# A change to a kernel

A Trainium2 kernel in raw Bass. Each change is traced through the code before it is run; then its result is given, and at the end why.

## The inputs

From the reference program:

~~~python
D_MODEL = 1024
BATCH = 1
SEQ = 512
DEPTH = 1
DEC_BATCH = 8
DEC_SEQ = 8
PAST_LEN = 2048
PAGE_SIZE = 128
D_MIX = D_MODEL
A_HEADS = 4
A_DK = 128
A_DV = 128
A_WIDTH = A_HEADS * A_DV
B_HEADS = 8
B_DH = 64
B_WIDTH = B_HEADS * B_DH
IDX_HEADS = 16
IDX_DIM = 64
TOPK_MAX = 256
ROPE_THETA = 500000.0
B_ROT = B_DH // 4
IDX_ROT = IDX_DIM // 4
HGRN_CHUNK = 64
Q_BLOCK = 128
LN_EPS = 1e-5
ALPHA = (2.0 * DEPTH) ** 0.25
BETA = (8.0 * DEPTH) ** -0.25
IN_WIDTHS = (A_HEADS * A_DK, A_HEADS * A_DK, A_WIDTH, A_WIDTH,
             B_WIDTH, B_WIDTH, B_WIDTH, B_WIDTH,
             IDX_HEADS * IDX_DIM, IDX_DIM, IDX_HEADS)
IN_OFFSETS = tuple(sum(IN_WIDTHS[: i + 1]) for i in range(len(IN_WIDTHS) - 1))
D_IN = sum(IN_WIDTHS)
kernel_name = "hymba_hgrn2_dsa_deepnorm_step"
_drawn_inputs = setup_inputs
def setup_inputs(seed: int = 0) -> dict:
    key = jax.random.key(seed)
    ks = jax.random.split(key, 16)
    n_pages = PAST_LEN // PAGE_SIZE
    n_used = DEC_BATCH * n_pages
    n_pool = (n_used * 5) // 4
    f32 = jnp.float32
    nrm = lambda k, shape, s: s * jax.random.normal(k, shape, f32)
    page_table = jax.random.permutation(ks[0], n_pool)[:n_used].reshape(DEC_BATCH, n_pages).astype(jnp.int32)
    return {
        "x_prompt": nrm(ks[1], (BATCH, SEQ, D_MODEL), 1.0),
        "x_sample": nrm(ks[2], (DEC_BATCH, DEC_SEQ, D_MODEL), 1.0),
        "cache_k": nrm(ks[3], (n_pool, DEPTH, PAGE_SIZE, B_HEADS, B_DH), 1.0),
        "cache_v": nrm(ks[4], (n_pool, DEPTH, PAGE_SIZE, B_HEADS, B_DH), 1.0),
        "cache_kidx": nrm(ks[5], (n_pool, DEPTH, PAGE_SIZE, IDX_DIM), 1.0),
        "state_hgrn": nrm(ks[6], (DEPTH, DEC_BATCH, A_HEADS, A_DK, A_DV), 0.5),
        "page_table": page_table,
        "w_in": nrm(ks[7], (DEPTH, D_MODEL, D_IN), D_MODEL ** -0.5),
        "hgrn_lb_logits": nrm(ks[8], (DEPTH + 1, A_HEADS * A_DK), 0.5),
        "hgrn_norm_g": 1.0 + nrm(ks[9], (DEPTH, A_DV), 0.02),
        "idx_norm_g": 1.0 + nrm(ks[10], (DEPTH, IDX_DIM), 0.02),
        "idx_norm_b": nrm(ks[11], (DEPTH, IDX_DIM), 0.02),
        "w_out": nrm(ks[12], (DEPTH, D_MIX, D_MODEL), BETA * D_MIX ** -0.5),
        "ln_g": 1.0 + nrm(ks[13], (DEPTH, D_MODEL), 0.02),
        "ln_b": nrm(ks[14], (DEPTH, D_MODEL), 0.02),
    }
def setup_inputs(seed=0):
    import zlib
    import numpy as np
    out = dict(_drawn_inputs(seed))
    spreads = {}
    factors = {'cache_k': 3.409,
     'cache_v': 2.709,
     'cache_kidx': 2.885,
     'hgrn_norm_g': 23.886,
     'idx_norm_b': 2.765,
     'ln_g': 7.447,
     'ln_b': 7.844}
    for name, (base, spread) in spreads.items():
        noise = np.random.default_rng([zlib.crc32(name.encode()), seed]).standard_normal(out[name].shape)
        drawn = base * np.exp(spread * noise) if base else spread * noise
        out[name] = __import__('jax').numpy.asarray(drawn.astype(out[name].dtype))
    for name, factor in factors.items():
        out[name] = (out[name] * factor).astype(out[name].dtype)
    return out
~~~

## The kernel

This version passes the check below. Parts that the changes do not touch are left out, as marked.

~~~python
from contextlib import ExitStack
import numpy as np
import concourse.bass as bass
from concourse import mybir
ALU = mybir.AluOpType
ACT = mybir.ActivationFunctionType
F32 = mybir.dt.float32
BF16 = mybir.dt.bfloat16
I32 = mybir.dt.int32
U8 = mybir.dt.uint8
AX = mybir.AxisListType
P = 128
D = 1024
SEQ = 512
NSEQ, NNEW = 8, 8
NS = NSEQ * NNEW
TOK = SEQ + NS
NT = SEQ // P
KC = D // P
HA = 4
HB, DH = 8, 64
HI = 16
PAGE, NPG = 128, 16
PAST = PAGE * NPG
W2 = HB * DH
LS = PAST + NS
# ... lines 27 to 31 left out
ROT = 8
# ... lines 33 to 35 left out
CH = 64
# ... lines 37 to 39 left out
def shape_constants():
    c = {}
    c["ident"] = np.eye(P, dtype=np.float32)
    half = ROT
# ... lines 44 to 60 left out
    pick = np.zeros((NS, NSEQ, 4, 32), np.float32)
    for s in range(NSEQ):
        for qq in range(NNEW):
            for hh in range(2):
                pick[s * NNEW + qq, s, :, hh * NNEW + qq] = 1
    c["pick"] = pick.reshape(NS, NSEQ * P)
    c["sameq"] = (np.arange(P)[:, None] % NNEW == np.arange(NS)[None, :] % NNEW).astype(np.float32)
    lv = np.zeros((P, len(LEVELS), CH), np.float32)
    s, t = np.arange(P)[:, None] % CH, np.arange(CH)[None, :]
# ... lines 70 to 76 stand in the diff
    c["ofseq"] = (np.arange(NS)[:, None] // NNEW == np.arange(NSEQ)[None, :]).astype(np.float32)
    return c
class Tally:
    def __init__(self, eng, sem, n=0):
        self.eng, self.sem, self.n = eng, sem, n
    def add(self, ins):
        ins.then_inc(self.sem, 1)
        self.n = self.n + 1
    def wait(self):
        self.eng.wait_ge(self.sem, self.n)
    def link(self, ins):
        self.add(ins)
        self.wait()
def hybrid_step(nc, x_prompt, x_sample, cache_k, cache_v, cache_kidx, state_hgrn, page_table,
# ... lines 91 to 94 left out
    w_rows = w_in[0].rearrange("(c p) n -> p c n", p=P)
# ... lines 96 to 98 left out
    with ExitStack() as ctx:
        def sb(name, shape, dt=F32):
            return ctx.enter_context(nc.sbuf_tensor(name, shape, dt))
        def sem(name):
            return ctx.enter_context(nc.semaphore(name))
        def sems(name, n):
            return [sem(f"{name}{i}") for i in range(n)]
        ident = sb("ident", [P, P])
        rope = sb("rope", [P, NT + 1, 2 * ROT])
        tri = sb("tri", [P, 3, P])
        own = sb("own", [NS, 3, NS])
        pick = sb("pick", [NS, NSEQ * P], BF16)
        sameq = sb("sameq", [P, NS])
# ... lines 112 to 118 stand in the diff
        late = sb("late", [P, 2 * 4 * TOK + (NT + 1) * W2 + PW])
        kT = late[:, 0:4 * TOK].rearrange("p (c n) -> p c n", c=4)
        qT = late[:, 4 * TOK:8 * TOK].rearrange("p (c n) -> p c n", c=4)
        gB = late[:, 8 * TOK:8 * TOK + (NT + 1) * W2].rearrange("p (t n) -> p t n", n=W2)
# ... lines 123 to 125 left out
        bias_s = sb("bias_s", [NS, LS], BF16)
        small = sb("small", [P, 192])
        gn = sb("gn", [P, P])
        wbuf = sb("wbuf", [P, 2, KC, 512])
        ARENA = 25600
        arena = sb("arena", [P, ARENA])
        at = [0]
        def carve(n):
            a = at[0]
            at[0] += n
            assert at[0] <= ARENA, at[0]
            return arena[:, a:a + n]
        psum = ctx.enter_context(nc.psum_tensor("banks", [P, 8, 512], F32))
# ... lines 139 to 141 left out
        q_tok = qi_tok[:, :, W2:D]
# ... lines 143 to 162 left out
        SCORES = at[0]
# ... lines 164 to 180 left out
        w_got = sems("w_got", 2)
# ... lines 182 to 184 left out
        roped = sem("roped")
# ... lines 186 to 190 left out
        bias_ok, sp_ok = sem("bias_ok"), sem("sp_ok")
# ... lines 192 to 197 left out
        prel, prelu, pacc, weighed = sem("prel"), sem("prelu"), sem("pacc"), sem("weighed")
# ... lines 199 to 201 left out
        halves_out = [0]
        ROWS = [P] * NT + [NS]
# ... lines 204 to 210 stand in the diff
        PB = 3
        RB = 3
# ... lines 213 to 220 left out
        SLOT = {x: n for n, x in enumerate(ORDER)}
        FIRST_TILE = {g: [x for x in ORDER if x[0] == g][0] for g in range(1, GB_)}
        LAST_TILE = {g: [x for x in ORDER if x[0] == g][-1] for g in range(1, GB_)}
        ROPED_QI = 1 + 1 + NT - QT0
        ROPED_Q = {t: ROPED_QI + NT + 1 + (SLOT[5, t] - SLOT[5, NT]) + 1 for t in range(NT + 1)}
# ... lines 226 to 230 left out
        aF = carve(8 * TOK).rearrange("p (c n) -> p c n", c=8)
        aT = carve((NT + 1) * D).rearrange("p (t n) -> p t n", n=D)
        osb = carve(NSEQ * P).rearrange("p (s n) -> p s n", n=P)
# ... lines 234 to 267 stand in the diff
        NG = 4 * NSEQ
        FEATURES = [4, 5, 6, 7, 0, 1, 2, 3]
        BY_TOKEN = {g: [(g, t, h) for t in range(NT) for h in range(2)] + [(g, NT, 0)] for g in (GB_, IA_)}
        UNITS = (BY_TOKEN[GB_][2:] + [("f", i, h) for i in FEATURES[:4] for h in range(2)] + BY_TOKEN[IA_]
                 + [("f", i, h) for i in FEATURES[4:] for h in range(2)])
        assert len(UNITS) == NG
        FILLS = ([(GB_, t) for t in range(NT + 1)] + [("f", i, h) for i in FEATURES[:4] for h in range(2)]
                 + [(IA_, t) for t in range(NT + 1)] + [("f", i, h) for i in FEATURES[4:] for h in range(2)]
                 + [(GA_, t) for t in range(NT + 1)])
# ... lines 277 to 287 stand in the diff
        at[0] = KEEP2
        xr = [carve(D) for _ in range(2)]
        assert at[0] <= LOADED
# ... lines 291 to 388 left out
        def load_w(e, g):
            c0, w = GROUPS[g]
            e.dma_start(wbuf[:, WB[g], :, 0:w], w_rows[:, :, c0:c0 + w]).then_inc(w_got[WB[g]], 16)
        with nc.Block() as block:
            @block.sync
            def _(sp):
# ... lines 395 to 398 left out
                sp.dma_start(gki[:, 0, :], idx_norm_g.partition_broadcast(P)).then_inc(ki_par_in, 16)
                sp.dma_start(gki[:, 1, :], idx_norm_b.partition_broadcast(P)).then_inc(ki_par_in, 16)
                sp.dma_start(rope[:], c_rope).then_inc(ki_par_in, 16)
                for dst, src in ((sameq, c_sameq), (own, c_own), (pick_f, c_pick), (tri, c_tri)):
                    sp.dma_start(dst[:], src).then_inc(const_in, 16)
                for a in range(2):
                    for h in range(HA):
                        sp.dma_start(lbl[:, a, h:h + 1], hgrn_lb_logits[a, h * P:(h + 1) * P].unsqueeze(1)).then_inc(lb_in, 16)
# ... lines 407 to 416 stand in the diff
                sp.dma_start(seqcols, c_seqcols).then_inc(par_in, 16)
                sp.wait_ge(o_ok, NSEQ)
                def load_x(t):
                    sp.dma_start(xr[t % 2][0:ROWS[t]], xp_rows[t] if t < NT else xs_rows).then_inc(xr_in[t % 2], 16)
                load_x(0)
                load_x(1)
                sp.wait_ge(fill, len(FILLS))
                for c in range(2):
                    sp.dma_start(wo[c], wo_rows[:, 4 * c:4 * c + 4]).then_inc(wo_in, 16)
                sp.wait_ge(ke_ok, len(UPDATES))
# ... lines 427 to 472 left out
            def _(pe):
# ... lines 474 to 539 left out
                def combine(s):
                    pe.wait_ge(relu_ok, 4 * s + 4)
                    for k in range(4):
                        mm = pe.matmul(psum[32 * k:32 * k + 32, CB + s // 4, :], w_seq[:, s, :],
                                       relu_s[s % 2][:, k * 512:(k + 1) * 512], start=(s % 4 == 0), stop=(s % 4 == 3),
                                       skip_group_check=True)
# ... lines 546 to 556 left out
                for s in range(NSEQ):
                    mm = pe.matmul(psum[:, TB, s * NNEW:(s + 1) * NNEW], qis[0:DH, s].rearrange("p h q -> p (h q)"),
                                   kiT[0:DH, SEQ + s * NNEW:SEQ + (s + 1) * NNEW], start=True, stop=True,
                                   skip_group_check=True)
# ... lines 561 to 564 left out
                def turn_queries(g, t):
# ... lines 566 to 568 left out
                    for job in query_jobs(t):
                        if job >= 2:
                            pe.wait_ge(qi_tr_ev, job - 1)
                        for c in range(4):
                            c0 = (4 * (job % 2) + c) * P
# ... lines 574 to 584 left out
                def turn(x, bank):
                    n = TURN_NO[x]
                    src, t = (k_tok, q_tok)[x[0] == "q"], x[1]
# ... lines 588 to 600 left out
                        turn(x, RB)
                pe.wait_ge(relu_ok, 4 * NSEQ)
# ... lines 603 to 631 stand in the diff
                    if s:
                        pe.wait_ge(o_ok, s)
# ... lines 634 to 648 stand in the diff
                    pe.wait_ge(p_ev, q_no(n) + 1)
                    pe.wait_ge(v_in[n % 2], 64 * (n // 2) + 64)
                    if g == 0 and s:
                        pe.wait_ge(o_ok, s)
# ... lines 653 to 664 stand in the diff
                    for j in range(4):
                        mm = pe.matmul(psum[32 * j:32 * j + 16, MB, M_O], pT_n[:, 32 * j:32 * j + 16],
                                       v_tok[:, NT, j * P:(j + 1) * P], start=True, stop=True, skip_group_check=True)
                    mm.then_inc(pv, 1)
                def feature_half(i, half, chunks):
                    n, m = FILL_NO["f", i, half], FEATURES.index(i)
                    if chunks[0] == 0:
                        pe.wait_ge(wf_in[m % 2], 16 * (m // 2) + 16)
# ... lines 673 to 678 left out
                def token_tile(g, t, chunks, bank=FB, free=None):
                    n = FILL_NO[g, t]
                    if chunks[0] == 0:
                        pe.wait_ge(w_got[WB[g]], 16 * WCOUNT[g])
                        pe.wait_ge(fill_ev, n if free is None else free)
                    split = 2 if t == NT else 1
                    for c in chunks:
                        for a in range(split):
                            mm = pe.matmul(psum[a * NS:a * NS + ROWS[t], bank, 0:512 // split],
                                           xT[:, c, t * P:t * P + ROWS[t]],
                                           wbuf[:, WB[g], c, a * 512 // split:(a + 1) * 512 // split],
                                           start=(c == 0), stop=(c == KC - 1), skip_group_check=(split == 2))
                    if chunks[-1] == KC - 1:
                        mm.then_inc(fill, 1)
                def unit(n, part):
                    kind, i, h = UNITS[n]
                    if kind == "f":
                        feature_half(i, h, range(4 * part, 4 * part + 4))
                    elif i == NT:
                        token_tile(kind, i, range(4 * part, 4 * part + 4))
                    else:
                        token_tile(kind, i, range(4 * h + 2 * part, 4 * h + 2 * part + 2))
                everything = range(KC)
                pe.wait_ge(proj_ev, max(n for n in range(len(ORDER)) if n % PB == FB) + 1)
                token_tile(GB_, 0, everything)
                pe.wait_ge(prelu, 3 * HI)
                for t in range(NT):
                    turn(("q", t), SB0 + 1 + t)
                pe.wait_ge(proj_ev, len(ORDER))
                pe.wait_ge(bias_ok, 1)
# ... lines 709 to 733 stand in the diff
                            pe.wait_ge(tr2_act, 8)
# ... lines 735 to 742 stand in the diff
                    if n >= 2:
                        pe.wait_ge(lv_ev, n - 1)
                    if n == 0:
                        pe.wait_ge(fill_ev, FILL_NO[GA_, 1] + 1)
# ... lines 747 to 754 left out
                    for h in range(HA):
                        for a in range(2 if c < NT else 1):
                            c0 = c * P + a * CH
                            mm = pe.matmul(psum[a * CH:(a + 1) * CH, 1 + n % 2, h * CH:(h + 1) * CH], kk[:, h, c0:c0 + CH],
                                           qq[:, h, c0:c0 + CH], start=True, stop=True, skip_group_check=True)
                    mm.then_inc(lv, 1)
                def prompt_logits(a):
# ... lines 762 to 768 stand in the diff
                    r = DH * (h % 2)
                    pe.matmul(psum[:, 3 + a % 2, 0:(b + 1) * P], qT[r:r + DH, h // 2, b * P:(b + 1) * P],
                              kT[r:r + DH, h // 2, 0:(b + 1) * P], start=True, stop=True).then_inc(lg, 1)
# ... lines 772 to 788 left out
                def turn_back(n, piece, r, width):
                    if n >= 2:
                        pe.wait_ge(turned_ev, n - 1)
                    for c in range(4):
                        src = piece(c)
# ... lines 794 to 984 left out
            def _(act):
# ... lines 986 to 1060 left out
                def load_wf(n):
                    act.dma_start(w_f[n % 2], w_rows[:, :, FEATURES[n] * P:(FEATURES[n] + 1) * P]).then_inc(wf_in[n % 2], 16)
# ... lines 1063 to 1068 left out
                def filled(x, bank=FB):
                    n = FILL_NO[x]
                    act.wait_ge(fill, n + 1)
                    if x[0] == "f":
                        _, i, h = x
# ... lines 1074 to 1077 left out
                    if t < NT:
                        nc.scalar.copy(dest[:, t, :], psum[:, bank, :]).then_inc(fill_ev, 1)
                        return
                    for a in range(2):
                        ins = nc.scalar.copy(dest[0:NS, t, a * 256:(a + 1) * 256], psum[a * NS:a * NS + NS, bank, 0:256])
                        if a == 0:
                            ins.then_inc(act_own, 1)
                    halves_out[0] += 1
                    act.wait_ge(act_own, halves_out[0])
                    ins.then_inc(fill_ev, 1)
# ... lines 1088 to 1105 stand in the diff
                        act.wait_ge(p_tr, 5 * s)
                    else:
                        act.wait_ge(banks_ok, 4)
                    nc.scalar.activation(probs_n[:, 0:NS], psum[:, MB, M_S], ACT.Exp, bias=nmx[s % 2][:, 4:5],
                                         accum_out=sums[s % 2][:, 4:5]).then_inc(ex, 1)
                    act.wait_ge(nm_ok, s + 1)
                    nc.scalar.activation(cexp[s % 2], nmx[s % 2], ACT.Exp, bias=nmax[s % 2], scale=-1.0).then_inc(c_ok, 1)
# ... lines 1113 to 1137 stand in the diff
                filled((GA_, 0), 0)
                nc.scalar.activation(qa, qa, ACT.Silu).then_inc(q_ok, 1)
                nc.scalar.activation(gB[:, 0:NT], gB[:, 0:NT], ACT.Silu).then_inc(gb_ok, 1)
# ... lines 1141 to 1151 left out
                def probs_out(a):
                    act.wait_ge(ltr, a + 1)
                    if a >= 2:
                        act.wait_ge(lpv, a - 1)
                    w = (JOB_BLOCK(a) + 1) * P
                    nc.scalar.copy(prT[a % 2][:, 0:w], psum[:, 5 + a % 2, 0:w]).then_inc(ltr_ev, 1)
# ... lines 1158 to 1180 left out
                def squares(t):
# ... lines 1182 to 1184 left out
                    for h in range(HA):
                        w = slice(h * P, (h + 1) * P)
                        nc.scalar.activation(sq[0:ROWS[t], w], oa[0:ROWS[t], t, w], ACT.Square,
                                             accum_out=ss[0:ROWS[t], t * HA + h:t * HA + h + 1]).then_inc(ss_ok, 1)
# ... lines 1189 to 1222 left out
            def _(dve):
# ... lines 1224 to 1255 left out
                for a, op in ((0, ALU.mult), (1, ALU.add)):
                    ins = nc.vector.tensor_tensor(kin, kin, gki[:, a, :].unsqueeze(1).to_broadcast([P, NT + 1, DH]), op)
# ... lines 1258 to 1262 left out
                def both(cols, view):
                    for h in range(2):
                        ins = nc.vector.tensor_copy(cols(h), view)
# ... lines 1266 to 1297 left out
                nc.vector.tensor_tensor(S[:, PAST:], S[:, PAST:], own[:, 1, :], ALU.add).then_inc(topk, 1)
                dve.wait_ge(lb_in, 2 * HA * 16)
                me.link(nc.vector.tensor_tensor(lb, lbl[:, 0], lbl[:, 1], ALU.max))
                nc.vector.tensor_tensor(lbt, lbl, lb.unsqueeze(1).to_broadcast([P, 2, HA]), ALU.subtract).then_inc(lb_ok, 1)
# ... lines 1302 to 1305 left out
                    nc.vector.match_replace(S, best[0:NS, 0, :], S, TAKEN).then_inc(topk, 1)
                dve.wait_ge(topk, 2 * (TOPK_S // 8) + 1)
# ... lines 1308 to 1343 stand in the diff
                    me.add(nc.vector.tensor_scalar(cexp[a], cexp[a], rtotal[a], None, ALU.mult))
                def gather_out(s):
                    share = cexp[s % 2]
                    me.wait()
                    dve.wait_ge(v_free, 4 * s + 4)
                    dve.wait_ge(pv, s + 1)
# ... lines 1350 to 1353 left out
                    nc.vector.scalar_tensor_tensor(osb[:, s, :], psum[:, MB, M_O], share[:, 4:5],
                                                   acc, ALU.mult, ALU.add).then_inc(o_ok, 1)
                def lower_bound():
                    dve.wait_ge(lb_ok, 2)
                    me.link(nc.vector.tensor_tensor(lbc, lbt[:, 0], lbt[:, 1], ALU.add))
# ... lines 1359 to 1364 stand in the diff
                    for h in range(2):
                        nc.vector.tensor_copy(
                            qbd_v[DH * h:DH * h + DH, :, :, NNEW * h:NNEW * h + NNEW],
                            qT[DH * h:DH * h + DH, :, SEQ:TOK].rearrange("p j (s q) -> p s j q", s=NSEQ)).then_inc(qbd_ok, 1)
                def rest_of_queries():
                    for t in (2, 3):
                        turned_out(dve, nc.vector.tensor_copy, tr2_dve, ("q", t), SB0 + 1 + t)
                    dve.wait_ge(tr2_dve, 2)
                    nc.vector.memset(psum[:, OB, :], 0.0).then_inc(banks_ok, 1)
                    nc.vector.memset(psum[:, MB, :], 0.0).then_inc(banks_ok, 1)
                    nc.vector.memset(probs_n, 0.0).then_inc(banks_ok, 1)
                    nc.vector.memset(v_tok[NS:P, NT, :], 0.0).then_inc(banks_ok, 1)
                base = 2 * (TOPK_S // 8) + 1
                def strike(k):
                    b, step = k % 3 + 1, k // 3
                    if k == 0:
                        dve.wait_ge(sp_ok, 3)
                    dve.wait_ge(topk, base + max(k - 2, 0))
                    if step % 2 == 0:
# ... lines 1384 to 1414 stand in the diff
                    if more:
                        negmax(n)
# ... lines 1417 to 1421 left out
                def prompt_bias():
                    dve.wait_ge(topk, base + 3 * NG)
# ... lines 1424 to 1435 left out
                def input_key():
                    dve.wait_ge(sig_ok, 2)
                    for h in range(HA):
                        ins = nc.vector.tensor_scalar(ky[:, h], ky[:, h], lbc[:, h:h + 1], None, ALU.mult)
# ... lines 1440 to 1456 left out
                def decay_by(l, c):
                    left, right = chunk_runs(l, c)
                    keys, queries = chunk(kE, l, c)[0], chunk(qE, l, c)[1]
# ... lines 1460 to 1466 left out
                def scores_out(n):
                    l, c = JOBS[n]
                    dve.wait_ge(lv, n + 1)
                    if c < NT:
                        out, mask, src = sc[:, c], levels[:, l], psum[:, 1 + n % 2, 0:HA * CH]
# ... lines 1472 to 1638 left out
            def _(pool):
# ... lines 1640 to 1683 left out
                def weigh(g, t):
                    for m in indexer_jobs(g, t):
                        b, h = m // HI + 1, m % HI
                        src = relu_p[:, m % 4, 0:(b + 1) * P]
# ... lines 1688 to 1699 left out
                for g, view in ((3, v_tok), (4, k_tok), (5, q_tok)):
# ... lines 1701 to 1709 left out
                    if out_p is not None:
                        pool.wait_ge(roped, n)
                        for t in range(NT):
                            store(out_p[0, t, 0].rearrange("p h d -> p (h d)"), view[:, t, :])
                        store(out_s[:, 0].rearrange("s t h d -> (s t) (h d)"), view[0:NS, NT, :])
# ... lines 1715 to 1725 stand in the diff
                pool.wait_ge(par_in, 16)
                pool.wait_ge(qe_ok, len(UPDATES) + 1)
                for h in range(HA):
                    if h == 2:
                        pool.wait_ge(lmax, NA)
                    nc.gpsimd.tensor_tensor(qx[h], seqcols.rearrange("p (s n) -> p s n", s=NSEQ),
                                            qE[:, h, SEQ:TOK].unsqueeze(1).to_broadcast([P, NSEQ, NS]),
                                            ALU.mult).then_inc(qx_ok, 1)
# ... lines 1734 to 1770 left out
    for i, shape in enumerate(_OUTS):
# ... lines 1772 to 1775 left out
~~~

## The check

Each version is built for the chip and then run in the instruction-level simulator with its race detector on. The run must end, and the outputs must be finite and agree with the reference within bounds. A version can fail by a data race, a semaphore race, a deadlock, NaN or inf, wrong values, a read of memory that it has not written, or a refusal by the build. The simulator fills memory that was never written with NaN and refuses most reads of bytes that still belong to an earlier tile.

## Change 1, to the kernel above

~~~diff
--- before.py
+++ after.py
@@ -70,7 +70,8 @@
     for i, b in enumerate(LEVELS):
         lv[:, i] = (s == t) if b == 0 else ((s // (2 * b) == t // (2 * b)) & (s % (2 * b) < b) & (t % (2 * b) >= b))
     p = np.arange(P)[:, None]
-    c["gather"] = np.concatenate([16 * (p // 16 == np.arange(8)[None, :]), p % 16], 1).astype(np.float32)
+    c["gather"] = np.concatenate([16 * (p // 16 == np.arange(8)[None, :]), p % 16,
+                                  p // NNEW % 2 == np.arange(2)[None, :]], 1).astype(np.float32)
     c["levels"] = lv.reshape(P, len(LEVELS) * CH)
     c["seqcols"] = np.broadcast_to(np.repeat(np.eye(NSEQ, dtype=np.float32), NNEW, 1).reshape(1, -1),
                                    (P, NSEQ * NS)).copy()
@@ -112,7 +113,7 @@
         runs = sb("runs", [P, HA * (TOK // NNEW + 2 * (SEQ // 16))])
         ofseq = sb("ofseq", [NS, NSEQ])
         gki = sb("gki", [P, 2, DH])
-        gather = sb("gather", [P, 9])
+        gather = sb("gather", [P, 11])
         rows = sb("rows", [P, NSEQ * 2], I32)
         pages = sb("pages", [1, NSEQ * NPG], I32)
         xT = sb("xT", [P, KC, TOK])
@@ -204,7 +205,7 @@
         GROUPS = [(G_KI, 80), (G_QI, 512), (G_QI + 512, 512), (G_VB, 512), (G_KB, 512), (G_QB, 512), (G_GB, 512),
                   (G_IA, 512), (G_GA, 512)]
         WB = (0, 1, 0, 1, 0, 1, 0, 0, 0)
-        WCOUNT = (0, 1, 1, 2, 2, 3, 3, 4, 5)
+        WCOUNT = (0, 1, 1, 2, 2, 3, 3, 3 + KC, 3 + 2 * KC)
         GB_, IA_, GA_ = 6, 7, 8
         BEFORE = 3
         QT0 = TOPK_P // P
@@ -234,34 +235,47 @@
         KEEP2 = at[0]
         qa, ky = aF[:, 0:HA], aF[:, HA:2 * HA]
         ia, ga = aT[:, :, 0:W2], aT[:, :, W2:D]
-        probs = [carve(512) for _ in range(2)]
-        pT = [carve(512) for _ in range(2)]
+        probs = [carve(2 * P) for _ in range(2)]
+        pT = [carve(2 * P) for _ in range(2)]
         probs_n, pT_n, acc = carve(P), carve(P), carve(P)
         assert at[0] <= LOADED
         at[0] = LOADED
-        k_buf = [carve(4 * W2).rearrange("p (g n) -> p g n", n=W2) for _ in range(2)]
+        k_buf = [carve(4 * W2) for _ in range(2)]
         w_f = [carve(KC * P).rearrange("p (c n) -> p c n", c=KC) for _ in range(2)]
-        qbd = carve(NSEQ * P)
+        q32 = carve(2 * W2)
         assert at[0] <= SCORES
         at[0] = SCORES
         v_buf = [carve(4 * W2).rearrange("p (g n) -> p g n", n=W2) for _ in range(2)]
+        masks = carve(W2).bitcast(BF16)
+        mark, marks_t, low = (carve(32) for _ in range(3))
+        row_sums = [carve(32) for _ in range(2)]
+        qst = arena[:, 23040:23040 + 2 * W2]
+        assert qst.shape == q32.shape and SCORES + LS + NS <= 23040
+        pick4 = runs[:, 0:256].bitcast(BF16)
+        tops = [runs[:, 256 + a * P:256 + (a + 1) * P].rearrange("p (g n) -> p g n", g=4) for a in range(2)]
+        sums_t = runs[:, 512:544]
+        qbd = ga[:, NT]
+        qdiag = [ga[:, 2 + a].rearrange("p (e b q) -> p e b q", e=16, b=4) for a in range(2)]
+        q32_v = q32.rearrange("p (t e c) -> p t e c", t=2, e=16)
         seq = [small[:, a:a + 32] for a in (0, 160)]
         nmx, sums, cexp = ([v[:, a:a + 5] for v in seq] for a in (0, 5, 10))
         nmax, total, rtotal = ([v[:, a:a + 1] for v in seq] for a in (15, 16, 17))
         scaled = [v[:, 18:23] for v in seq]
         qbd_v = qbd.rearrange("p (s j n) -> p s j n", s=NSEQ, j=4)
         spare = wbuf[:, 1].rearrange("p c n -> p (c n)")
-        kg = [spare[:, b * 2048:(b + 1) * 2048].rearrange("p (j n) -> p j n", j=4) for b in range(2)]
+        kg = [spare[:, b * 2048:(b + 1) * 2048] for b in range(2)]
+        kg_v = [v.rearrange("p (t e c) -> p e t c", t=4, c=32) for v in kg]
         k_in, v_in = sems("k_in", 2), sems("v_in", 2)
         v_free = sem("v_free")
         wf_in, fill, fill_ev = sems("wf_in", 2), sem("fill"), sem("fill_ev")
         sig_ok = sem("sig_ok")
-        kg_tr, kg_dve, kg_act = sem("kg_tr"), sem("kg_dve"), sem("kg_act")
+        kg_ok, new_in, masks_got, q_zero = sem("kg_ok"), sem("new_in"), sem("masks_got"), sem("q_zero")
+        turned_new, diag_ok, qdiag_ok = sem("turned_new"), sem("diag_ok"), sem("qdiag_ok")
         qk, mx, ex = sem("qk"), sem("mx"), sem("ex")
         p_tr, p_ev, pv = sem("p_tr"), sem("p_ev"), sem("pv")
         nm_ok, c_ok, o_ok = sem("nm_ok"), sem("c_ok"), sem("o_ok")
         qbd_ok, banks_ok = sem("qbd_ok"), sem("banks_ok")
-        FB, KB0, SB0, PTB, OB, MB = 0, 1, 3, 5, 6, 7
+        FB, SB0, PTB, OB, MB = 0, 3, 5, 6, 7
         M_S, M_O, M_P = slice(64, 128), slice(128, 256), slice(256, 384)
         NPAGES = cache_k.shape[0]
         HALF = TOK // 2
@@ -277,11 +291,18 @@
         FILL_NO = {x: n for n, x in enumerate(FILLS)}
         def q_no(n):
             return 5 * (n // 4) + n % 4
-        def page_loads(e, cache, buf, arrived, n):
+        def ex_no(n):
+            return 9 * (n // 4) + 2 * (n % 4) + 2
+        def value_pages(e, n):
             for i in range(4):
                 pg = e.value_load(pages[0:1, 4 * n + i:4 * n + i + 1], min_val=0, max_val=NPAGES - 1)
-                e.dma_start(buf[n % 2][:, i, :],
-                            cache[bass.ds(pg, 1), 0].rearrange("a p h d -> p (a h d)")).then_inc(arrived[n % 2], 16)
+                e.dma_start(v_buf[n % 2][:, i, :],
+                            cache_v[bass.ds(pg, 1), 0].rearrange("a p h d -> p (a h d)")).then_inc(v_in[n % 2], 16)
+        def key_pages(e, n, which):
+            for i in which:
+                pg = e.value_load(pages[0:1, 4 * n + i:4 * n + i + 1], min_val=0, max_val=NPAGES - 1)
+                e.dma_start(k_buf[n % 2][32 * i:32 * i + 32],
+                            cache_k[bass.ds(pg, 1), 0].rearrange("a (p t) h d -> (a p) (t h d)", t=4)).then_inc(k_in[n % 2], 16)
         def hold(dve, value):
             dve.wait_ge(topk, value)
             nc.vector.memset(small[:, 95:96], 0.0)
@@ -407,10 +428,37 @@
                 sp.dma_start(gn[:], hgrn_norm_g.partition_broadcast(P)).then_inc(gn_in, 16)
                 sp.wait_ge(pages_in, 32)
                 sp.wait_ge(comb, NSEQ)
-                for n in range(NG):
-                    if n >= 2:
-                        sp.wait_ge(kg_tr, 4 * (n - 1))
-                    page_loads(sp, cache_k, k_buf, k_in, n)
+                key_pages(sp, 0, range(4))
+                key_pages(sp, 1, range(4))
+                sp.wait_ge(roped, ROPED_Q[NT])
+                for t in range(2):
+                    for a in range(4):
+                        sp.dma_start(qst[32 * a:32 * a + 32, t * W2:(t + 1) * W2],
+                                     q_tok[32 * t:32 * t + 32, NT, :]).then_inc(new_in, 16)
+                sp.wait_ge(bias_ok, 1)
+                for a in range(2):
+                    for i in range(4):
+                        sp.dma_start(masks[32 * i:32 * i + 32, a * W2:(a + 1) * W2].rearrange("p (g n) -> p g n", g=4),
+                                     bias_s[32 * a:32 * a + 32, 0:PAST].rearrange("p (g i n) -> p i g n", g=4, i=4)[:, i]
+                                     ).then_inc(masks_got, 16)
+                def weight_pieces(g, pieces):
+                    c0, w = GROUPS[g]
+                    for c in pieces:
+                        sp.dma_start(wbuf[:, WB[g], c, 0:w], w_rows[:, c, c0:c0 + w]).then_inc(w_got[WB[g]], 16)
+                for n in range(2, NG):
+                    sp.wait_ge(kg_ok, 2 * (n - 1))
+                    key_pages(sp, n, range(2))
+                    kind, i, h = UNITS[n - 3]
+                    if n > 2 and kind == "f" and h == 1 and FEATURES.index(i) + 2 < len(FEATURES):
+                        m = FEATURES.index(i) + 2
+                        sp.wait_ge(fill, FILL_NO[kind, i, h] + 1)
+                        sp.dma_start(w_f[m % 2], w_rows[:, :, FEATURES[m] * P:(FEATURES[m] + 1) * P]).then_inc(wf_in[m % 2], 16)
+                    if 8 <= n < 16:
+                        sp.wait_ge(fill, FILL_NO[GB_, NT] + 1)
+                        weight_pieces(IA_, [n - 8])
+                    if n >= NG - 7:
+                        sp.wait_ge(fill, FILL_NO[IA_, NT] + 1)
+                        weight_pieces(GA_, [n - NG + 8] if n > NG - 7 else [0, 1])
                 sp.wait_ge(qk, 5 * NSEQ)
                 sp.dma_start(levels_f, c_levels.rearrange("p (l n) -> p l n", l=NLEV)).then_inc(lev_in, 16)
                 sp.wait_ge(v_free, NG)
@@ -603,29 +651,29 @@
                 pe_project(pe, LATER)
                 pe_project(pe, tiles(3, 0, NT + 1), turn_queries)
                 pe_project(pe, late_tiles(), relevance_and_turns)
-                def turn_keys(n, half):
-                    if half == 0:
-                        pe.wait_ge(k_in[n % 2], 64 * (n // 2) + 64)
-                    for j in (2 * half, 2 * half + 1):
-                        pe.wait_ge((kg_dve, kg_act)[j % 2], 2 * n + j // 2)
-                        for i in range(4):
-                            mm = pe.transpose(psum[:, KB0 + j % 2, i * P:(i + 1) * P],
-                                              k_buf[n % 2][:, i, j * P:(j + 1) * P], ident[:])
-                        mm.then_inc(kg_tr, 1)
                 def queries(s, j):
-                    return qbd[:, s * P + 32 * j:s * P + 32 * j + 32]
+                    return qbd[:, s * NS + 16 * j:s * NS + 16 * j + 16]
                 def logits(n):
                     s, g = n // 4, n % 4
-                    pe.wait_ge(kg_dve, 2 * n + 2)
-                    pe.wait_ge(kg_act, 2 * n + 2)
+                    if n == 0:
+                        pe.wait_ge(masks_got, 8 * 16)
+                        pe.wait_ge(diag_ok, 1)
                     if n >= 2:
-                        pe.wait_ge(ex, q_no(n - 2) + 1)
-                    bank = psum[:, SB0 + n % 2, :]
-                    pe.matmul(bank, pick[:, s * P:(s + 1) * P], bias_s[:, g * 512:(g + 1) * 512], start=True, stop=False,
-                              skip_group_check=True)
-                    for j in range(4):
-                        mm = pe.matmul(bank[32 * j:32 * j + 32, :], queries(s, j), kg[n % 2][:, j, :],
-                                       start=False, stop=(j == 3), skip_group_check=True)
+                        pe.wait_ge(ex, ex_no(n - 2))
+                    if g == 0:
+                        pe.wait_ge(qdiag_ok, 4 * (s + 1))
+                    bank = psum[:, SB0 + n % 2, 0:2 * P]
+                    page = masks[:, (4 * (s // 4) + g) * P:(4 * (s // 4) + g + 1) * P].rearrange("p (n t) -> p t n", t=4)
+                    pe.matmul(bank, pick4[:, s % 4 * P:(s % 4 + 1) * P], page.unsqueeze(1).to_broadcast([P, 2, 4, 32]),
+                              start=True, stop=False, skip_group_check=True)
+                    pe.wait_ge(kg_ok, 2 * n + 2)
+                    for u in range(2):
+                        for e in range(2):
+                            for j in range(4):
+                                d = 4 * j + 2 * u + e
+                                mm = pe.matmul(bank[32 * j:32 * j + 32, u * P:(u + 1) * P],
+                                               qdiag[s % 2][:, d].rearrange("p b q -> p (b q)"), kg_v[n % 2][:, d],
+                                               start=False, stop=(e == 1), skip_group_check=True)
                     mm.then_inc(qk, 1)
                 def logits_new(s):
                     bank = psum[:, MB, M_S]
@@ -634,15 +682,15 @@
                     pe.matmul(bank, pick[:, s * P:(s + 1) * P], bias_s[:, PAST:LS], start=True, stop=False,
                               skip_group_check=True)
                     for j in range(4):
-                        mm = pe.matmul(bank[32 * j:32 * j + 32, :], queries(s, j), kT[:, j, SEQ:TOK],
+                        mm = pe.matmul(bank[32 * j:32 * j + 16, :], queries(s, j), kT[:, j, SEQ:TOK],
                                        start=False, stop=(j == 3), skip_group_check=True)
                     mm.then_inc(qk, 1)
                 def turn_probs(n):
-                    pe.wait_ge(ex, q_no(n) + 1)
+                    pe.wait_ge(ex, ex_no(n))
                     if n:
                         pe.wait_ge(p_ev, q_no(n - 1) + 1)
-                    for i in range(4):
-                        mm = pe.transpose(psum[:, PTB, i * P:(i + 1) * P], probs[n % 2][:, i * P:(i + 1) * P], ident[:])
+                    for u in range(2):
+                        mm = pe.transpose(psum[:, PTB, u * P:(u + 1) * P], probs[n % 2][:, u * P:(u + 1) * P], ident[:])
                     mm.then_inc(p_tr, 1)
                 def values(n):
                     s, g = n // 4, n % 4
@@ -653,12 +701,12 @@
                     for i in range(4):
                         for j in range(4):
                             mm = pe.matmul(psum[32 * j:32 * j + 16, OB, g * P:(g + 1) * P],
-                                           pT[n % 2][:, i * P + 32 * j:i * P + 32 * j + 16],
+                                           pT[n % 2][:, (4 * j + i) * 16:(4 * j + i) * 16 + 16],
                                            v_buf[n % 2][:, i, j * P:(j + 1) * P], start=(i == 0), stop=(i == 3),
                                            skip_group_check=True)
                     mm.then_inc(v_free, 1)
                 def turn_probs_new(s):
-                    pe.wait_ge(ex, 5 * s + 5)
+                    pe.wait_ge(ex, 9 * s + 9)
                     pe.transpose(psum[:, MB, M_P], probs_n, ident[:]).then_inc(p_tr, 1)
                 def values_new(s):
                     pe.wait_ge(p_ev, 5 * s + 5)
@@ -709,25 +757,14 @@
                 for n in range(NG + 1):
                     last = n == NG
                     if not last:
-                        turn_keys(n, 0)
                         unit(n, 0)
+                        unit(n, 1)
                     else:
-                        token_tile(GA_, 0, everything[:4])
+                        token_tile(GA_, 0, everything)
                     if n:
                         turn_probs(n - 1)
                     if n and n % 4 == 0:
                         turn_probs_new(n // 4 - 1)
-                    if not last:
-                        turn_keys(n, 1)
-                        unit(n, 1)
-                    else:
-                        token_tile(GA_, 0, everything[4:])
-                    if n == 1:
-                        pe.wait_ge(banks_ok, 4)
-                    if n:
-                        values(n - 1)
-                    if n and n % 4 == 0:
-                        values_new(n // 4 - 1)
                     if not last:
                         if n == 0:
                             pe.wait_ge(qbd_ok, 2)
@@ -735,8 +772,12 @@
                         logits(n)
                         if n % 4 == 3:
                             logits_new(n // 4)
-                pe.wait_ge(kg_dve, 2 * NG)
-                pe.wait_ge(kg_act, 2 * NG)
+                    if n == 1:
+                        pe.wait_ge(banks_ok, 4)
+                    if n:
+                        values(n - 1)
+                    if n and n % 4 == 0:
+                        values_new(n // 4 - 1)
                 token_tile(GA_, 1, everything, 1, 0)
                 def level_job(n):
                     l, c = JOBS[n]
@@ -762,7 +803,7 @@
                     h, b = JOB_HEAD(a), JOB_BLOCK(a)
                     if a == 0:
                         pe.wait_ge(tr2_dve, 2)
-                        pe.wait_ge(ex, 5 * NSEQ)
+                        pe.wait_ge(ex, 9 * NSEQ)
                         pe.wait_ge(o_ok, NSEQ)
                     if a >= 2:
                         pe.wait_ge(lmax, a - 1)
@@ -1088,18 +1129,34 @@
                 filled((GB_, 0))
                 for t in range(2):
                     turned_out(act, nc.scalar.copy, tr2_act, ("q", t), SB0 + 1 + t)
-                def keys_out(n, j):
-                    act.wait_ge(kg_tr, 4 * n + j + 1)
-                    if j == 1 and n >= 2:
-                        act.wait_ge(qk, q_no(n - 2) + 1)
-                    nc.scalar.copy(kg[n % 2][:, j, :], psum[:, KB0 + 1, :]).then_inc(kg_act, 1)
+                def queries_apart_by_page(s):
+                    c = s % 4 * NNEW
+                    if s >= 2:
+                        act.wait_ge(qk, 5 * (s - 1))
+                    for b in range(4):
+                        r = slice(32 * b, 32 * b + 32)
+                        nc.scalar.copy(qdiag[s % 2][r, :, b, :], q32_v[r, s // 4, :, c:c + NNEW]).then_inc(qdiag_ok, 1)
                 def exponential(n):
                     s, g = n // 4, n % 4
                     act.wait_ge(mx, q_no(n) + 1)
                     if n >= 2:
                         act.wait_ge(p_tr, q_no(n - 2) + 1)
-                    nc.scalar.activation(probs[n % 2], psum[:, SB0 + n % 2, :], ACT.Exp, bias=nmx[s % 2][:, g:g + 1],
-                                         accum_out=sums[s % 2][:, g:g + 1]).then_inc(ex, 1)
+                    for u in range(2):
+                        nc.scalar.activation(probs[n % 2][:, u * P:(u + 1) * P].rearrange("p (n t) -> p t n", t=4),
+                                             psum[:, SB0 + n % 2, u * P:(u + 1) * P].rearrange("p (t n) -> p t n", t=4),
+                                             ACT.Exp, bias=tops[s % 2][:, g, u:u + 1],
+                                             accum_out=row_sums[s % 2][:, 2 * g + u:2 * g + u + 1]).then_inc(ex, 1)
+                def probs_out(n):
+                    act.wait_ge(p_tr, q_no(n) + 1)
+                    if n >= 2:
+                        act.wait_ge(v_free, n - 1)
+                    nc.scalar.copy(pT[n % 2].rearrange("p (c u q) -> p c u q", c=16, u=2),
+                                   psum[:, PTB, 0:2 * P].rearrange("p (u c q) -> p c u q", u=2, q=NNEW)).then_inc(p_ev, 1)
+                def probs_new_out(s):
+                    act.wait_ge(p_tr, 5 * s + 5)
+                    if s:
+                        act.wait_ge(pv, s)
+                    nc.scalar.copy(pT_n, psum[:, MB, M_P]).then_inc(p_ev, 1)
                 def exponential_new(s):
                     act.wait_ge(mx, 5 * s + 5)
                     if s:
@@ -1113,25 +1170,31 @@
                 act.wait_ge(pacc, 3 * HI)
                 act.wait_ge(stored, STORES)
                 act.wait_ge(tr2, len(TURNS))
+                act.wait_ge(q_zero, 1)
+                act.wait_ge(turned_new, 1)
+                queries_apart_by_page(0)
+                queries_apart_by_page(1)
                 for n in range(NG + 1):
                     if n:
                         exponential(n - 1)
                     if n and n % 4 == 0:
                         exponential_new(n // 4 - 1)
                     if n < NG:
-                        keys_out(n, 1)
-                        keys_out(n, 3)
                         kind, i, h = UNITS[n]
                         if kind == "f":
                             filled((kind, i, h))
-                            m = FEATURES.index(i)
-                            if h == 1 and m + 2 < len(FEATURES):
-                                load_wf(m + 2)
                         elif h == 1 or i == NT:
                             filled((kind, i))
-                            if i == NT:
-                                load_w(act, kind + 1)
-                act.wait_ge(kg_tr, 4 * NG)
+                    if n:
+                        probs_out(n - 1)
+                    if n and n % 4 == 0:
+                        probs_new_out(n // 4 - 1)
+                    if n % 4 == 0 and 4 < n < NG:
+                        queries_apart_by_page(n // 4)
+                    if n + 2 < NG:
+                        act.wait_ge(kg_ok, 2 * (n + 1))
+                        key_pages(act, n + 2, range(2, 4))
+                act.wait_ge(kg_ok, 2 * NG)
                 nc.scalar.activation(fg, ky, ACT.Sigmoid).then_inc(sig_ok, 1)
                 act.wait_ge(sig_ok, 1)
                 nc.scalar.activation(ky, ky, ACT.Sigmoid, scale=-1.0).then_inc(sig_ok, 1)
@@ -1308,36 +1371,46 @@
                 me.add(nc.vector.tensor_scalar(bias_s[:, 0:PAST], S[:, 0:PAST], 0.9 * TAKEN, MASKED, ALU.is_gt, ALU.mult))
                 me.link(nc.vector.tensor_scalar(newbias, S[:, PAST:], 0.9 * TAKEN, MASKED, ALU.is_gt, ALU.mult))
                 nc.vector.tensor_tensor(bias_s[:, PAST:], newbias, own[:, 2, :], ALU.add).then_inc(bias_ok, 1)
-                def keys_out(n, j):
-                    dve.wait_ge(kg_tr, 4 * n + j + 1)
-                    if j == 0 and n >= 2:
+                def turn_keys(n):
+                    dve.wait_ge(k_in[n % 2], 64 * (n // 2) + 64)
+                    if n >= 2:
                         dve.wait_ge(qk, q_no(n - 2) + 1)
-                    nc.vector.tensor_copy(kg[n % 2][:, j, :], psum[:, KB0, :]).then_inc(kg_dve, 1)
+                    for a in range(2):
+                        w = slice(1024 * a, 1024 * a + 1024)
+                        nc.vector.transpose(kg[n % 2][:, w], k_buf[n % 2][:, w]).then_inc(kg_ok, 1)
+                def over_pages(op, mid, src):
+                    nc_in = src.rearrange("p (i q) -> p q i", i=4).unsqueeze(1).to_broadcast([P, 4, NNEW, 4])
+                    me.link(nc.vector.tensor_reduce(mid.rearrange("p (i q) -> p i q", i=4), nc_in, AX.X, op))
                 def negmax(n):
                     s, g = n // 4, n % 4
                     dve.wait_ge(qk, q_no(n) + 1)
-                    if g == 0 and s >= 2:
-                        dve.wait_ge(c_ok, s - 1)
-                    nc.vector.tensor_reduce(nmx[s % 2][:, g:g + 1], psum[:, SB0 + n % 2, :], AX.X, ALU.max,
-                                            negate=True).then_inc(mx, 1)
+                    if n >= 8:
+                        dve.wait_ge(ex, ex_no(n - 8))
+                    me.link(nc.vector.tensor_reduce(mark[:, 0:2], psum[:, SB0 + n % 2, 0:2 * P].rearrange("p (u n) -> p u n", u=2),
+                                                    AX.X, ALU.max, negate=True))
+                    me.link(nc.vector.transpose(marks_t, mark))
+                    over_pages(ALU.min, low, marks_t)
+                    nc.vector.transpose(tops[s % 2][:, g], low).then_inc(mx, 1)
+                def by_heads(dst, first, second):
+                    me.link(nc.vector.tensor_scalar(dst, first, gather[:, 9:10], None, ALU.mult))
+                    me.link(nc.vector.scalar_tensor_tensor(dst, second, gather[:, 10:11], dst, ALU.mult, ALU.add))
                 def negmax_new(s):
                     dve.wait_ge(qk, 5 * s + 5)
                     nc.vector.tensor_reduce(nmx[s % 2][:, 4:5], psum[:, MB, M_S], AX.X, ALU.max, negate=True).then_inc(mx, 1)
                     dve.wait_ge(mx, 5 * s + 5)
+                    if s >= 2:
+                        dve.wait_ge(c_ok, s - 1)
+                    by_heads(nmx[s % 2][:, 0:4], tops[s % 2][:, :, 0], tops[s % 2][:, :, 1])
                     nc.vector.tensor_reduce(nmax[s % 2], nmx[s % 2], AX.X, ALU.min).then_inc(nm_ok, 1)
-                def probs_out(n):
-                    dve.wait_ge(p_tr, q_no(n) + 1)
-                    if n >= 2:
-                        dve.wait_ge(v_free, n - 1)
-                    nc.vector.tensor_copy(pT[n % 2], psum[:, PTB, :]).then_inc(p_ev, 1)
-                def probs_new_out(s):
-                    dve.wait_ge(p_tr, 5 * s + 5)
-                    if s:
-                        dve.wait_ge(pv, s)
-                    nc.vector.tensor_copy(pT_n, psum[:, MB, M_P]).then_inc(p_ev, 1)
                 def shares(s):
                     a = s % 2
                     dve.wait_ge(c_ok, s + 1)
+                    dve.wait_ge(ex, 9 * (s + 1))
+                    me.link(nc.vector.transpose(marks_t, row_sums[a]))
+                    over_pages(ALU.add, low, marks_t)
+                    me.link(nc.vector.transpose(sums_t, low))
+                    of_page = sums_t[:, 0:8].rearrange("p (g u) -> p g u", u=2)
+                    by_heads(sums[a][:, 0:4], of_page[:, :, 0], of_page[:, :, 1])
                     me.link(nc.vector.tensor_tensor_reduce(scaled[a], cexp[a], sums[a], 1.0, 0.0, ALU.mult, ALU.add,
                                                            total[a]))
                     me.link(nc.vector.reciprocal(rtotal[a], total[a]))
@@ -1359,6 +1432,9 @@
                     me.link(nc.vector.reciprocal(lbc, lbc))
                     me.link(nc.vector.tensor_tensor(lb, lbt[:, 0], lbc, ALU.mult))
                     me.link(nc.vector.tensor_scalar(lbc, lb, -1.0, 1.0, ALU.mult, ALU.add))
+                def new_queries():
+                    dve.wait_ge(new_in, 8 * 16)
+                    nc.vector.transpose(q32, qst).then_inc(turned_new, 1)
                 def decode_queries():
                     me.link(nc.vector.memset(qbd, 0.0))
                     dve.wait_ge(tr2_act, TURN_NO["q", NT] + 1)
@@ -1384,31 +1460,34 @@
                         nc.vector.max(best[:, b, :], SP[b]).then_inc(topk, 1)
                     else:
                         nc.vector.match_replace(SP[b], best[:, b, :], SP[b], TAKEN).then_inc(topk, 1)
+                new_queries()
                 dve.wait_ge(pacc, 3 * HI)
+                for a in range(4):
+                    ins = nc.vector.tensor_copy(pick4[:, a * P:(a + 1) * P].rearrange("p (c i q) -> p c i q", c=4, i=4),
+                                                ident[:].rearrange("p (i s q) -> p s i q", i=4, s=4)[:, a].unsqueeze(1)
+                                                .to_broadcast([P, 4, 4, NNEW]))
+                    if a < 3:
+                        me.add(ins)
+                me.wait()
+                ins.then_inc(diag_ok, 1)
+                me.add(nc.vector.memset(mark, 0.0))
+                me.add(nc.vector.memset(row_sums[0], 0.0))
+                me.add(nc.vector.memset(row_sums[1], 0.0))
+                me.wait()
                 dve.wait_ge(roped, ROPED_Q[NT - 1])
                 dve.wait_ge(stored, STORES)
                 for n in range(NG + 1):
                     s, g = n // 4, n % 4
                     more = n < NG
-                    apart = g == 1 and s > 0
                     if more:
-                        keys_out(n, 0)
+                        turn_keys(n)
                     if n == 0:
                         decode_queries()
-                    if apart:
+                        rest_of_queries()
+                    if g == 1 and s > 0:
                         gather_out(s - 1)
-                    elif more:
+                    if more:
                         strike(3 * n)
-                    if n:
-                        probs_out(n - 1)
-                    if g == 0 and s:
-                        probs_new_out(s - 1)
-                    if more:
-                        keys_out(n, 2)
-                        if apart:
-                            strike(3 * n)
-                        if n == 0:
-                            rest_of_queries()
                         strike(3 * n + 1)
                     if g == 0 and s:
                         shares(s - 1)
@@ -1715,11 +1794,16 @@
                 assert NSTORE[0] == STORES
                 pool.wait_ge(ofseq_in, 16)
                 pool.wait_ge(gn_in, 16)
+                pool.wait_ge(pacc, 3 * HI)
+                me.link(nc.gpsimd.memset(ga[:, 2], 0.0))
+                nc.gpsimd.memset(ga[:, 3], 0.0).then_inc(q_zero, 1)
                 pool.wait_ge(bias_ok, 1)
                 for m in range(NG):
                     if m >= 2:
                         pool.wait_ge(v_free, m - 1)
-                    page_loads(pool, cache_v, v_buf, v_in, m)
+                    if m == 1:
+                        pool.wait_ge(turned_new, 1)
+                    value_pages(pool, m)
                 pool.wait_ge(v_free, NG)
                 nc.gpsimd.memset(sc, 0.0).then_inc(sc_z, 1)
                 nc.gpsimd.memset(sc_n, 0.0).then_inc(sc_z, 1)
~~~

### Trace

1. The diff in order.
 - `gather` grows from 9 to 11 columns (head-parity masks).
 - `WCOUNT` for groups 7 and 8 becomes 3+KC and 3+2·KC.
 - `probs` and `pT` shrink to 256 columns. `qbd` moves to `ga[:, NT]`, `qdiag` goes to `ga[:, 2..3]`, and `qst`, `masks`, `pick4`, `tops`, `sums_t`, `q32` are new.
 - New semaphores are `kg_ok`, `new_in`, `masks_got`, `q_zero`, `turned_new`, `diag_ok`, `qdiag_ok`.
 - Key pages split between sync (i 0,1) and act (i 2,3), and weights load in pieces.
 - PE loses the key transposes, and `logits` uses `qdiag`. `values` moves after `logits`.
 - Act takes `probs_out`; DVE takes `turn_keys`, `negmax` by page, and `shares`.
 - Pool zeroes `qdiag`, and waits `turned_new` before value unit 1.

2. Weight counts. `WB[7]=WB[8]=0`. Earlier loads on `w_got[0]` number three (groups 0, 2, 4, 6 give counts 0+1, 1+1, 2+1, 3+1). The entry for group 6 is 3 while group 4 has 2 and group 0 has 0. In the old table group 7 had 4 and group 8 had 5, so count equals loads including its own, with group 0 arriving elsewhere. The new thresholds are 16·11 and 16·19. Pieces: n = 8..15 gives 8 pieces of IA_. For GA_, n=25 gives [0,1] and n=26..31 gives n−24 = 2..7, eight in all. The sums agree.

3. Do the weight waits deadlock? UNITS holds GB_ tiles t=1..3 (two halves) and NT: `BY_TOKEN[GB_][2:]` is units 0..6. Features 0..3 are units 7..14, IA_ is 15..23, and features 4..7 are 24..31. Sync at n=8 waits `kg_ok` ≥ 14 (key turn 6), then fill of (GB_,NT), which is unit 6. PE at trip 6 needs nothing from key 8. At n=15 sync waits `kg_ok` 28, which is turn 13, then issues piece 7. Unit 15 needs it, and PE at trip 15 comes after. At n=25, IA_ NT is unit 23 and sync needs `kg_ok` 48, turn 23. GA_ is used in trip 32. All later than issue.

4. Feature loads. Sync at n looks at `UNITS[n-3]`, for f, h=1. Feature unit m, h=1 is unit 8, 10, 12, 14, so n=11, 13, 15, 17 load m = 2, 3, 4, 5. Feature 4 h=1 is unit 25 at n=28 and loads m=6, and feature 5 at unit 27, n=30, loads 7. Feature 6 is first used at unit 28, feature 7 at unit 30. Key 28 waits `kg_ok` 54, turn 26, and `fill` of unit 25. Turn 26 on DVE follows `negmax(25)`, which follows `logits(25)`. PE at trip 28 waits for this load while sync needs only unit 25. Feature 7 at n=30 waits turn 28, whose DVE wait is `qk` of 26, and unit 27; PE trip 30 is later. Feature 2 at n=11 is for unit 11. Sync waits turn 9 (`kg_ok` 20 = 2·10). Fine. Each `w_f` slot is filled after its reader's `fill`.

5. Key pipeline. Act at trip n waits `kg_ok` 2(n+1), that is turns 0..n, then loads n+2 (i 2,3). DVE `turn_keys(n)` waits `k_in[n%2]` ≥ 64(n//2)+64; both queues add to it. Can increments of the next generation count early? Sync issues pages of n+2 after `kg_ok` ≥ 2(n+1), after turn n completed, which itself met all of generation n. Closed. Act trip 0 waits turn 0, and its own `filled` for trip 0 needs unit 0 and 1: `UNITS[0]` has h=0, so no wait. No cycle with DVE trip 0, which waits `k_in` from sync alone for n=0,1.

6. PE trip 0: `logits(0)` waits `masks_got` 128, `diag_ok`, `qdiag_ok` 4, `kg_ok` 2. The masks need `bias_ok`, and sync issues them after `roped` with `qst`. `qdiag_ok` needs `q_zero` and `turned_new`. Pool emits `q_zero` after `pacc`, and before its value loop. Act trip 1 runs `exponential(0)` then `probs_out(0)`, which needs `p_tr` 1. PE trip 1 does `turn_probs(0)` after `ex_no(0)=2`. `values(0)` waits `p_ev`, after `logits(1)`. Act trip 2 `exponential(1)` waits `mx`, `p_tr`. PE `logits(2)` waits `ex` `ex_no(0)`. No cycle.

7. Exponent counts. Per sequence: 8 halves plus one new gives 9. `ex_no(n)` = 9s+2g+2, `exponential_new` ends at 9s+9, matching. `p_ev` order on act: `probs_out(4s+3)` then `probs_new_out(s)`, so q_no(4s+3)+1 = 5s+4, then 5s+5. Order of `p_tr`: `turn_probs(3)`, `turn_probs_new(0)`. Act: `probs_new_out` waits 5s+5, matches. `exponential_new(s)` waits `p_tr` 5s. PE `turn_probs_new` follows `ex` 9s+9, produced in act trip n before `probs_out`. Consistent.

8. PTB reuse: `turn_probs(n)` waits `p_ev` q_no(n−1)+1. For n=4 that is 4, while `probs_new_out(0)` is later and uses MB. `MB` sharing: `logits_new(s)` is now issued in trip 4s+3, before `values(4s+2)`; `turn_probs_new(s)` and `values_new(s)` follow in trip 4s+4. `values_new(s)` now comes after `logits(4s+4)`, which touches SB0 only. `logits_new(1)` in trip 7 comes after `values_new(0)` in trip 4; its waits are partly omitted. DVE `gather_out(s-1)` at g=1 reads MB M_O after `pv`; at trip 7, `logits_new(1)` waits `o_ok` s per the printed fragment.

9. DVE: `gather_out(0)` in trip 5 waits `v_free` 4 and `pv` 1. PE emits those in trip 4 after `logits(4)`, which needs `kg_ok` 10 (DVE trip 4) and `qdiag_ok` 8 (queries for s=1, done before the loop). `values_new(0)` waits `p_ev` 5. For s=2, `queries_apart_by_page(2)` runs in act trip 8 after `probs_new_out(1)`, which needs PE `turn_probs_new(1)` in trip 8, before `logits(8)`. `qk` 5 is met by then. Fine. `shares(s-1)` in DVE trip 4s needs `c_ok` s; act `exponential_new` comes in act trip 4s, independent of DVE trip 4s beyond `nm_ok` from trip 4s−1.

10. DVE `negmax(n)`, n≥8, waits `ex_no(n-8)` before overwriting `tops`. `low` and `marks_t` are reused: `nc.vector.transpose(tops, low).then_inc(mx,1)` is not in `me`, yet the next `over_pages` writes `low`. Is that transpose ordered before the next write of `low`? At trip n+1 `negmax(n+1)` waits `qk` of n+1; `logits(n+1)` itself waits `ex_no(n-1)`, but `turn_probs(n)` ahead of it waits `ex_no(n)`, which follows `mx` of n. Between them DVE runs `turn_keys`, strikes (waiting on `topk`) and four linked ops: `mark` reduce, transpose to `marks_t`, then reduce into `low`. Links wait on `me`, later increments of the same engine. The Trainium skill calls VectorE a strict FIFO and says a following operation does not start until the pipe empties, unless it is not held, though it warns that this does not make a read after write safe. For write after read, completion of a later operation on the FIFO engine follows the earlier one; `low` is written after two linked waits on later DVE operations. Closed by in-order completion. `shares` in the same trip writes `low` after `negmax`, or before, likewise behind linked operations.

11. New memory. `mark[:, 2:32]` and `row_sums` columns 8..31 are zeroed and waited on before the loop. `row_sums` is then written by act; the memset reaches act through `mx`. `tops` transposes write all 32 columns. `q32` is wholly written from `qst`, whose 128 partitions receive eight DMAs, 8·16. `mark`, `row_sums` lie in `SCORES` space at 2·2048+512+96 on: these bytes held decode scores, and `pacc` and `bias_ok` order are ahead. `v_buf[1]` may overlap nothing of `qst`? `SCORES + LS + NS <= 23040`, and value unit 1 waits `turned_new`, so the author placed `qst` over `v_buf[1]` or the prompt area; `masks` lies after both buffers, at SCORES+4096.

12. Does `masks` overlap `qst`? ARENA is 25600. `carve` asserts SCORES+4096+512+96+64 ≤ 25600, so SCORES ≤ 20832; `qst` spans 23040..24064. `v_buf` ends at SCORES+4096. If SCORES = 20832, `masks` spans 24928.. and `qst` lies in `v_buf[1]` (22880..24928). `masks` begins below 24064 only if SCORES < 19968. The layout up to `SCORES` is omitted, so SCORES is not computable; the pool wait for unit 1 implies that `qst` meets `v_buf[1]`. `masks` is written only after `bias_ok`, while sync issues the `qst` DMAs before that wait. The score tiles `S`, in SCORES..SCORES+LS, precede `qst` by assertion. Unresolved only in the layout.

13. Operands. `nc.vector.transpose` over [128, 1024] works on 32×32 blocks, as the Trainium skill says of DVE. `kg` row 32b+c after transpose holds channel c of block, tokens across columns; `kg_v` takes `(t e c)` to `e t c`, 128 moving columns matching `u*P`. Query: `qst` partition 32a+r copies token rows, transposed to `q32[32a + c, (t,e), r]`. `qdiag[d]` is diagonal by page block b, width 32 columns (b,q). Rows 32b contract page b with head chunk d of 16. Head j pair: d=4j+2u+e covers head 2j+u, halves e. Output row (i,q), columns (t, n): correct by page. `start=False` after the mask product covers all 128 rows.

14. Probabilities: columns reorder to n·4+t, token order p·4+t. Transpose gives partition = token, column u·128+32j+8i+q. `probs_out` maps to (c=4j+i, u, q), and `values` reads 16 columns at (4j+i)·16 as (u,q). Output rows 32j+8u+q agree with `by_heads` parity p//8%2. `over_pages` reduces i by index i·8+q then broadcasts four ways; after the transpose back each row gets its own (q) top. `tops[:, g, u]` on partition 32j+8i+q: transpose of `low` yields row (i,q), column u. Correct for both (i,q) and (u,q) use.

15. `logits_new` writes 16 of 32 rows per j, with the pick product covering all. Rows 16..31 are finite. `qbd` in `ga[:, NT]`: width 512 = NSEQ·64, memset by `decode_queries` in trip 0, and GA_ tiles fill later. GA_ tile 0 goes to `ga[:,0]`; tiles 2..4 follow the loop, after all logits. `runs` is used as scratch at 0..544; its width is 4·(72+64)=544, an exact fit. Its use besides this scratch is on omitted lines.

16. Forecast. Counts, cycles, shapes and buffer turnover all close. The riskiest new access is `qst`, over arena bytes that other tiles share, closed toward values by `pool.wait_ge(turned_new, 1)` and toward scores by the assertion. Residual risk lies in `runs` and in arena placement.

Verdict before the run: it passes the check (chance of passing: 66 in 100).

### Result

The version passed the check. It also gave the right result on a Trainium2 chip.

## Why change 1 passed

A near version failed with a semaphore race:

~~~text
SemaphoreRace: DVE (I-6898) increments semaphore 194:qbd_ok from 8 to 9 and is not ordered after PE (I-1932)'s wait for it >= 2, which can be met by Activation (I-5176) (incremented it to 1), Activation (I-5177) (incremented it to 2) and also by Activation (I-5176) (incremented it to 1) and this update: on hardware the wait may pass after either.
~~~

From that version to this one:

~~~diff
--- before.py
+++ after.py
@@ -271,5 +271,5 @@
         sig_ok = sem("sig_ok")
         kg_ok, new_in, masks_got, q_zero = sem("kg_ok"), sem("new_in"), sem("masks_got"), sem("q_zero")
-        turned_new, diag_ok = sem("turned_new"), sem("diag_ok")
+        turned_new, diag_ok, qdiag_ok = sem("turned_new"), sem("diag_ok"), sem("qdiag_ok")
         qk, mx, ex = sem("qk"), sem("mx"), sem("ex")
         p_tr, p_ev, pv = sem("p_tr"), sem("p_ev"), sem("pv")
@@ -662,5 +662,5 @@
                         pe.wait_ge(ex, ex_no(n - 2))
                     if g == 0:
-                        pe.wait_ge(qbd_ok, 2 + 4 * (s + 1))
+                        pe.wait_ge(qdiag_ok, 4 * (s + 1))
                     bank = psum[:, SB0 + n % 2, 0:2 * P]
                     page = masks[:, (4 * (s // 4) + g) * P:(4 * (s // 4) + g + 1) * P].rearrange("p (n t) -> p t n", t=4)
@@ -1136,5 +1136,5 @@
                     for b in range(4):
                         r = slice(32 * b, 32 * b + 32)
-                        nc.scalar.copy(qdiag[s % 2][r, :, b, :], q32_v[r, s // 4, :, c:c + NNEW]).then_inc(qbd_ok, 1)
+                        nc.scalar.copy(qdiag[s % 2][r, :, b, :], q32_v[r, s // 4, :, c:c + NNEW]).then_inc(qdiag_ok, 1)
                 def exponential(n):
                     s, g = n // 4, n % 4
~~~

The easiest place to break was the query handshake. `decode_queries` on DVE signals `qbd` with two `qbd_ok` increments, and PE waits `pe.wait_ge(qbd_ok, 2)` at n == 0. The change adds a second producer, the Activation copies into `qdiag`, four per call, with two calls before the loop.

In the near version those copies also incremented `qbd_ok`. The eight Activation increments explain the message's "from 8 to 9" for DVE. PE's wait for 2 could therefore be met by Activation I-5176 and I-5177 alone, or by one of them and DVE's update. It then proved nothing about `qbd`, which `logits_new(0)` reads through `queries(s, j)`. The near wait `2 + 4 * (s + 1)` is 6 at s = 0, so eight Activation increments met that as well.

Here `.then_inc(qdiag_ok, 1)` and `pe.wait_ge(qdiag_ok, 4 * (s + 1))` use a semaphore with one printed producer, in order on one engine. `qbd_ok` keeps only DVE's two increments among the printed lines, as in the kernel before the change. The rule behind the message: an increment that a wait does not count, and that could stand in for one that it counts, must be ordered after the wait or after the increments that it counts. What the near version would compute on a chip was not run.

The trace in hindsight. The forecast was right, but no step tested who increments `qbd_ok`. Steps 6 and 9 followed `qdiag_ok` to the Activation copies and left out the `qbd_ok` wait.

Step 2 is false in "groups 0, 2, 4, 6 give counts 0+1, 1+1, 2+1, 3+1": those `WCOUNT` entries are 0, 1, 2, 3.

Step 6 is false in "`exponential(1)` waits `mx`, `p_tr`": the `p_tr` wait stands under `if n >= 2`, so `exponential(1)` waits only for `mx`.

Step 8 is false in "its waits are partly omitted": every line of `logits_new` is printed, and its one wait is `pe.wait_ge(o_ok, s)` for s above 0.

Step 10 is false in "four linked ops": `negmax` has three, and the third writes `low`.

Step 11 is false in placing `mark` "at 2·2048+512+96 on": `mark` starts at SCORES+4608, and `row_sums` at SCORES+4704. Its "these bytes held decode scores" has no printed support either: step 12 itself ends `S` at SCORES+LS, which is SCORES+2112.

Steps 11, 12 and 15 rested partly on left-out lines. Step 12 also guessed from the pool's wait where `qst` lies. The pass settles the open doubts about arena placement and `runs` for this run.

To carry over. When a change adds a second engine that signals PE in a handshake, list every increment of the semaphore and check that each increment that a wait does not count, and that could stand in for one that it counts, is ordered after that wait or after the increments that it counts; a separate semaphore per producer keeps a small wait such as `qbd_ok` 2 meaningful.
